# A change to a kernel

A Trainium2 kernel in raw Bass. Each change is traced through the code before it is run; then its result is given, and at the end why.

## The inputs

From the reference program:

~~~python
D_MODEL = 1024
BATCH = 1
SEQ = 256
DEPTH = 2
DEC_BATCH = 8
DEC_SEQ = 4
PAST_LEN = 1024
PAGE_SIZE = 128
HEAD_DIM = 64
MIX_W = D_MODEL
CONV_CH = MIX_W // 4
CONV_WIDTH = 31
ATTN_GROUPS = ((128, 1), (512, 4), (2048, 16))
HEADS_PER_GROUP = (MIX_W - CONV_CH) // 2 // HEAD_DIM // len(ATTN_GROUPS)
ATTN_HEADS = HEADS_PER_GROUP * len(ATTN_GROUPS)
ATTN_W = ATTN_HEADS * HEAD_DIM
ATTN_SCALE = HEAD_DIM ** -0.5
RWKV_HEADS = (MIX_W - CONV_CH - ATTN_W) // HEAD_DIM
RWKV_W = RWKV_HEADS * HEAD_DIM
LORA_DECAY = 64
LORA_AAA = 64
LORA_GATE = 128
LNX_EPS = 64e-5
ROPE_THETA = 10000.0
MEM_TOKENS = 256
XATTN_HEADS = 4
XATTN_HEAD_DIM = D_MODEL // XATTN_HEADS
D_FF = 2816
NORM_EPS = 1e-6
A_COLS = 2 * CONV_CH
B_COLS = 3 * ATTN_W
C_COLS = 3 * RWKV_W + LORA_DECAY + LORA_AAA + LORA_GATE
IN_COLS = A_COLS + B_COLS + C_COLS
F32 = jnp.float32
kernel_name = 'hymba_conv_dilated_rwkv7_macaron_step'
~~~

The reference program's inputs, by name, type and shape:

~~~text
x_prompt: float32 [1, 256, 1024]
x_sample: float32 [8, 4, 1024]
cache_conv: float32 [2, 8, 30, 256]
cache_win1_k: float32 [2, 8, 128, 2, 64]
cache_win1_v: float32 [2, 8, 128, 2, 64]
cache_win2_k: float32 [2, 8, 512, 2, 64]
cache_win2_v: float32 [2, 8, 512, 2, 64]
cache_win3_k: float32 [2, 8, 1024, 2, 64]
cache_win3_v: float32 [2, 8, 1024, 2, 64]
state_shift: float32 [2, 8, 1408]
state_wkv: float32 [2, 8, 6, 64, 64]
cache_mem_k: float32 [2, 8, 256, 4, 256]
cache_mem_v: float32 [2, 8, 256, 4, 256]
mem_prompt: float32 [1, 256, 1024]
ffn1_norm: float32 [2, 1024]
ffn1_w_gate: float32 [2, 1024, 2816]
ffn1_w_up: float32 [2, 1024, 2816]
ffn1_w_down: float32 [2, 2816, 1024]
mix_norm: float32 [2, 1024]
w_in: float32 [2, 1024, 3072]
w_out: float32 [2, 1024, 1024]
conv_w: float32 [2, 31, 256]
conv_b: float32 [2, 256]
conv_ln_g: float32 [2, 256]
conv_ln_b: float32 [2, 256]
rwkv_shift_mix: float32 [2, 1408]
rwkv_w0: float32 [2, 384]
rwkv_w_up: float32 [2, 64, 384]
rwkv_a0: float32 [2, 384]
rwkv_a_up: float32 [2, 64, 384]
rwkv_g_up: float32 [2, 128, 384]
rwkv_k_k: float32 [2, 384]
rwkv_k_a: float32 [2, 384]
rwkv_r_k: float32 [2, 6, 64]
rwkv_lnx_g: float32 [2, 384]
rwkv_lnx_b: float32 [2, 384]
xattn_norm: float32 [2, 1024]
mem_norm: float32 [2, 1024]
xattn_w_q: float32 [2, 1024, 1024]
xattn_w_kv: float32 [2, 1024, 2048]
xattn_w_o: float32 [2, 1024, 1024]
ffn2_norm: float32 [2, 1024]
ffn2_w_gate: float32 [2, 1024, 2816]
ffn2_w_up: float32 [2, 1024, 2816]
ffn2_w_down: float32 [2, 2816, 1024]
final_norm: float32 [1024]
~~~

## The kernel

This version passes the check below. Parts that the changes do not touch are left out, as marked.

~~~python
from contextlib import ExitStack
import numpy as np
import concourse.bass as bass
from concourse import mybir
F32 = mybir.dt.float32
F32R = mybir.dt.float32r
ALU = mybir.AluOpType
ACT = mybir.ActivationFunctionType
AX_X = mybir.AxisListType.X
P = 128
DEPTH, D_MODEL, D_FF = 2, 1024, 2816
TP, DEC_BATCH, DEC_SEQ = 256, 8, 4
TS = DEC_BATCH * DEC_SEQ
T = TP + TS
PAST_LEN = 1024
MEM = 256
KT = D_MODEL // P
FT = D_FF // P
HD = 64
TAPS = 31
HIST = TAPS - 1
GROUPS = ((128, 1), (512, 4), (2048, 16))
G = len(GROUPS)
CACHED = tuple(min(w, PAST_LEN) for w, _ in GROUPS)
ATTN_SCALE, X_SCALE = HD ** -0.5, 256 ** -0.5
NORM_EPS, CONV_EPS, LNX_EPS = 1e-6, 1e-5, 64e-5
HALF_DECAY = 0.5 * float(np.exp(-0.5))
NEG = -1e30
J = 3
LEVELS = (2, 4, 8, 16, 32)
HC = 2 * J * HD
CHUNKS = 7 * 32 + 8
K_BANKS = (1, 2, 3, 6, 0, 7)
V_BANKS = (6, 7, 6, 7, 0, 1, 2, 3)
LORA_AT, NORM_AT, SPREAD_AT = 11, 13, 17
SPREAD_BANKS = (4, 5, 7)
RAW = 6
IN_BANKS = tuple((n + 4) % 7 for n in range(7))
C_LO, C_G, C_K, C_R, C_V = 0, 1, 2, 5, 8
NC_TILES = 11
IN_TILES = 24
IN_SEQ = (10, 11, 12, 13, 14, 15, *range(10), *range(16, IN_TILES))
SLAB = 2048
NSLOT = 4
MEMK_EARLY = 6
K_EARLY = 4
EARLY = KT // 2
# ... lines 48 to 53 stand in the diff
          ("memk", 8), ("memv", 8), ("o", 4), ("ffn2", 33))
UNIT = SLAB // 2
NW = 3
VALUE_ORDER = (4, 5, 0, 1, 2, 3, 6, 7)
CACHES = ("wink", "winv", "memk", "memv")
ORDER = [(_name, _i) for _name, _n in STAGES for _i in range(_n)]
ORDER.remove(("out", 0))
ORDER.insert(ORDER.index(("wink", 0)), ("out", 0))
_first = ORDER.index(("in", 0))
ORDER[_first:_first + IN_TILES // 2] = [("in", _t // 2) for _t in IN_SEQ[::2]]
for _i in range(K_EARLY // 2):
    ORDER.remove(("kv", _i))
    ORDER.insert(ORDER.index(("q", 0)), ("kv", _i))
for _i in range(MEMK_EARLY):
    ORDER.remove(("memk", _i))
    ORDER.insert(ORDER.index(("kv", _i + K_EARLY // 2)) + 1, ("memk", _i))
PARKED = tuple(("memv", _i) for _i in range(4))
PARKED_BEHIND = {("kv", 4): (0, 1, 2), ("kv", 7): (3,)}
for _key in PARKED:
    ORDER.remove(_key)
NSLAB = len(ORDER)
ORDER += PARKED
SLAB_AT = {key: n for n, key in enumerate(ORDER)}
UNITS, NUNIT, UNIT_OF_SLAB = {}, 0, {}
for _n, (_name, _i) in enumerate(ORDER):
    if _name not in CACHES:
        UNITS.setdefault(_name, NUNIT)
        UNIT_OF_SLAB[_n] = NUNIT
        NUNIT += 2
def kv_unit(i):
    return UNIT_OF_SLAB[SLAB_AT["kv", i // 2]] + i % 2
SLAB_OF_UNIT = {u + half: (n, half) for n, u in UNIT_OF_SLAB.items() for half in range(2)}
RUN_ENDS = (UNITS["out"], UNITS["o"], NUNIT)
EXTRA = UNITS["out"] + NW
EXTRA_AT = 16384
ROUNDS = NSLAB // NSLOT
REST = NSLAB - ROUNDS * NSLOT
ARENA = 23910
NSTORE = 9
PAR, NPAR = {}, 0
for _name, _n in (("ffn1", 8), ("mix", 8), ("xattn", 8), ("mem", 8), ("ffn2", 8), ("final", 8), ("conv_w", 2 * TAPS),
                  ("conv_b", 2), ("conv_g", 2), ("conv_beta", 2), ("shift", NC_TILES), ("w0", J), ("a0", J),
                  ("k_k", J), ("k_a", J), ("r_k", J), ("lnx_g", J), ("lnx_b", J), ("state_shift", NC_TILES * 8),
                  ("lora", 2 * J * P)):
    PAR[_name] = NPAR
    NPAR += _n
CON, NCON = {}, 0
for _name, _n in (("ident", P), ("ones", P), ("heads", P), ("turn", P), ("cos", T), ("sin", T), ("mask", 2 * G * TP),
                  ("mask_s", G * (P + TS)), ("ident64", HD), ("level1", 2 * HD), ("levels", len(LEVELS) * HD), ("strict", P), ("upper", P),
                  ("s_masks", 6 * TS), ("s_batch", DEC_BATCH), ("scan", J * T), ("spread", P)):
    CON[_name] = NCON
    NCON += _n
def constants():
    c = np.zeros((P, NCON), np.float32)
    def put(name, a, rows=P):
        a = np.asarray(a, np.float32).reshape(rows, -1)
        c[:rows, CON[name]:CON[name] + a.shape[1]] = a
    i = np.arange(P)
    put("ident", np.eye(P))
    put("ones", np.ones((P, P)))
    put("heads", i[:, None] // HD == i[None] // HD)
    turn = np.zeros((P, P))
    for m in range(P):
        turn[m + 32 if m % HD < 32 else m - 32, m] = -1.0 if m % HD < 32 else 1.0
    put("turn", turn)
    half = HD // 2
    inv = np.power(np.float32(10000.0), -np.arange(half, dtype=np.float32) / np.float32(half)).astype(np.float32)
    pos = np.concatenate([np.arange(TP), np.tile(PAST_LEN + np.arange(DEC_SEQ), DEC_BATCH)]).astype(np.float32)
    ang = (inv[i % half][:, None] * pos[None]).astype(np.float32)
    put("cos", np.cos(ang))
    put("sin", np.sin(ang))
# ... lines 125 to 154 left out
    put("s_batch", i[:TS, None] // DEC_SEQ == np.arange(DEC_BATCH)[None], rows=TS)
# ... lines 156 to 166 left out
    def done(self, ins, name=None):
        if ins is not self.last:
            self.n += 1
            ins.then_inc(self.sem, 1)
            self.last = ins
        if name is not None and self.recording:
            assert self.at.setdefault(name, self.n) == self.n, name
        return ins
# ... lines 175 to 183 left out
    def value(self, l, name):
        return l * self.total + (self.total + (self.known.get(name, 1) if self.known else 1))
# ... lines 186 to 189 left out
def program(nc, x_in, mem_in, stream, small, consts, conv_hist, wkv_in, copies, outs, known=None):
    (y_out, conv_out, kv_out, shift_out, wkv_p_out, wkv_s_out, memk_out, memv_out) = outs
    known = known or {}
    with ExitStack() as ctx:
# ... lines 194 to 210 left out
        con = sb("con", [P, NCON])
# ... lines 212 to 219 left out
        arena = sb("arena", [P, ARENA])
        arena_at = nc.sbuf_base - ARENA * 4
        def c(name, n, rows=P, at=0):
            return con[0:rows, CON[name] + at:CON[name] + at + n]
# ... lines 224 to 302 left out
        tok = take(3, J * P)
        blocks1 = [xs[:, 0:8, :].rearrange("p c t -> p (c t)")[:, i * HC:(i + 1) * HC] for i in range(6)]
        lab, tm, xm, lo, ym, corner = zip(blocks0, blocks1)
        toks = [tok, h_free[:, J + 1:, :].rearrange("p c t -> p (c t)").rearrange("p (k c) -> p k c", k=3)]
# ... lines 307 to 313 left out
        def vsel(b):
            part, at = ((0, 0), (1, 4), (2, 7))[(b >= 4) + (b >= 7)]
            return vsel_parts[part][0:TS, b - at, :]
# ... lines 317 to 319 left out
        tok2 = take(3, J * P)
# ... lines 321 to 325 left out
        vtok = tok[:, 0:2, :].rearrange("p c (g d) -> p c g d", g=G)
        vtok_s = tok[:, 2, :].rearrange("p (g d) -> p g d", g=G)
# ... lines 328 to 349 left out
        pool_done = sem("pool_done")
# ... lines 351 to 364 left out
        TL, VL, SL, PL = (Line(s, known.get(n)) for s, n in ((tensor_done, "t"), (vector_done, "v"), (scalar_done, "s"),
                                                             (pool_done, "p")))
# ... lines 367 to 372 left out
        def _(sp):
            first, gains = CON["turn"], PAR["conv_w"]
# ... lines 375 to 381 left out
            sp.dma_start(con[:, 0:first], consts[:, 0:first]).then_inc(start_landed, 16)
            flat = stream.rearrange("l n p c -> (l n) p c")
            for l in range(DEPTH):
                for n in range(0 if l else 1, NSLAB):
# ... lines 386 to 392 left out
                    if l == 0 and n == NSLOT + 4:
                        sp.dma_start(con[:, first:], consts[:, first:]).then_inc(con_landed, 16)
# ... lines 395 to 398 left out
                        sp.wait_ge(tensor_done, TL.value(l, reader))
                        if i == 3:
                            sp.wait_ge(stored, store_value(l, "memk"))
                        sp.dma_start(parked[i], stream[l, NSLAB + i]).then_inc(parked_landed[i], 16)
                    if n % 5 == 4 and n // 5 < len(copies):
                        src, dst = copies[n // 5]
                        sp.dma_start(dst[l], src[l]).then_inc(copied, 16)
            per = KT // Y_PARTS
            for part in range(Y_PARTS):
                k = slice(part * per, (part + 1) * per)
                sp.wait_ge(vector_done, VL.value(DEPTH - 1, ("final", "h", k.stop - 1)))
                sp.dma_start(y_out[:, k], h[:, k]).then_inc(y_stored, 16)
            sp.wait_ge(copied, 16 * 6 * DEPTH)
            sp.wait_ge(y_stored, 16 * Y_PARTS)
        @block.gpsimd
        def _(pool):
            n_stores = [0]
            def store(dst, src, name):
                pool.dma_start(dst, src).then_inc(stored, 16)
                n_stores[0] += 1
                stores[name] = n_stores[0]
            def presum(l, tag, n):
                for k in range(1, n):
                    pool.wait_ge(scalar_done, SL.value(l, (tag, "sq", k)))
                    if k > 1:
                        pool.wait_ge(pool_done, PL.value(l, (tag, "added", k - 1)))
                    PL.done(nc.gpsimd.tensor_tensor(sq[:, 0, :], sq[:, 0, :], sq[:, k, :], ALU.add), (tag, "added", k))
            pool.sem_inc(pool_done, PL.total)
            nc.gpsimd.memset(hid[:, FT - 1, :], 0.0).then_inc(cleared, 1)
            for l in range(DEPTH):
                n_stores[0] = 0
                PL.begin_layer()
                presum(l, "ffn1", PRESUM["ffn1"])
                if l == 0:
                    pool.wait_ge(con_landed, 48)
                presum(l, "mix", EARLY)
                pool.wait_ge(vector_done, VL.value(l, ("ffn1", "x", KT - 1)))
                pool.wait_ge(tensor_done, TL.value(l, ("ffn1", "down", 1)))
                pool.dma_start(us4[:, :, :, 0:HIST], conv_hist[l]).then_inc(layer_landed, 16)
                pool.wait_ge(vector_done, VL.value(l, "kk_rec"))
                par = par_all[:, l, :]
                def products(tap):
                    for ch in range(2):
                        w = par[:, PAR["conv_w"] + ch * TAPS + tap:PAR["conv_w"] + ch * TAPS + tap + 1]
                        bias = par[:, PAR["conv_b"] + ch:PAR["conv_b"] + ch + 1]
                        out = (prod[:, tap % 2, ch, :] if tap else ycv[:, ch, :])[:, 0:TP]
                        if tap:
                            p_ = nc.gpsimd.tensor_scalar(out, up[:, ch, tap:tap + TP], w, None, ALU.mult)
                        else:
                            p_ = nc.gpsimd.tensor_scalar(out, up[:, ch, tap:tap + TP], w, bias, ALU.mult, ALU.add)
                        PL.done(p_)
                    PL.done(p_, ("products", tap))
                products(0)
                products(1)
                for tap in range(1, POOL_TAPS):
                    if tap + 1 < POOL_TAPS:
                        if tap > 1:
                            pool.wait_ge(pool_done, PL.value(l, ("summed", tap - 1)))
                        products(tap + 1)
                    pool.wait_ge(pool_done, PL.value(l, ("products", tap)))
                    if tap > 1:
                        pool.wait_ge(pool_done, PL.value(l, ("summed", tap - 1)))
                    PL.done(nc.gpsimd.tensor_tensor(ycv[:, :, 0:TP], ycv[:, :, 0:TP], prod[:, tap % 2, :, 0:TP], ALU.add), ("summed", tap))
                pool.wait_ge(scalar_done, SL.value(l, ("u", 1)))
                pool.dma_start(memx, mem_in).then_inc(mem_landed, 16)
                store(conv_out[l, :, :, 0:HIST], up[:, :, TP:TP + HIST], "conv_p")
                store(conv_out[l, :, :, HIST:].rearrange("p a (b t) -> p a b t", b=DEC_BATCH)[:, 0],
                      us4[:, 0, :, DEC_SEQ:], "conv_s0")
                store(conv_out[l, :, :, HIST:].rearrange("p a (b t) -> p a b t", b=DEC_BATCH)[:, 1],
                      us4[:, 1, :, DEC_SEQ:], "conv_s1")
# ... lines 469 to 474 stand in the diff
                pool.wait_ge(scalar_done, SL.value(l, ("in", IN_TILES - 1)))
                store(kv_out[l], qkv[:, G:3 * G, :], "kv")
                pool.wait_ge(vector_done, VL.value(l, ("state", 1)))
                store(wkv_p_out[l], st, "wkv_p")
                pool.wait_ge(vector_done, VL.value(l, "wkv_s"))
                store(wkv_s_out[l], wkv_s, "wkv_s")
                pool.wait_ge(vector_done, VL.value(l, ("x_out", 0)))
                pool.wait_ge(stored, store_value(l, "wkv_s"))
                PL.done(nc.gpsimd.memset(qz, 0.0), "qz_clear")
                presum(l, "xattn", PRESUM["xattn"])
                pool.wait_ge(scalar_done, SL.value(l, ("kx", KT - 1)))
                store(memk_out[l], kx, "memk")
                pool.wait_ge(scalar_done, SL.value(l, ("vx", 7)))
                pool.wait_ge(tensor_done, TL.value(l, "oxs"))
                store(memv_out[l], vx, "memv")
                presum(l, "ffn2", PRESUM["ffn2"])
            assert n_stores[0] == NSTORE
            presum(DEPTH - 1, "final", EARLY)
            pool.wait_ge(stored, 16 * NSTORE * DEPTH)
        def landed(l, n):
            s = n % NSLOT
            per = ROUNDS + (s < REST)
            return slab_landed[s], l * (16 * per) + 16 * (n // NSLOT + 1)
        def raw_unit(u):
            n, half = SLAB_OF_UNIT[u]
            return slots[:, n % NSLOT, half * UNIT:(half + 1) * UNIT]
        def next_unit(u):
            if EXTRA - NW <= u <= EXTRA:
                return u + NW + 1 if u < EXTRA else None
            return u + NW if all(not u < end <= u + NW for end in RUN_ENDS) else None
        def unit_before(u):
            return u - NW - (EXTRA < u <= EXTRA + NW)
        def w_slot(l, u):
            return (l * (NUNIT - 1) + u - (u > EXTRA)) % NW
        def w_halves(l, u):
            if u == EXTRA:
                return w_more
            return w_hi[:, w_slot(l, u), :], w_lo[:, w_slot(l, u), :]
        def next_or_own(l, tag, k):
            return (l - 1, "next") if tag == "ffn1" and k < EARLY else (l, tag)
        def ffn_banks(t):
            return ((4, 5), (6, 3))[t] if t < 2 else ((t % 2) * 2, (t % 2) * 2 + 1)
        def unit_head(u):
            return u // 2
        def sample_out(a):
            return a[:, :, TP:T].rearrange("p (h a) c -> p a h c", a=2)
        def head_columns():
            return bank[4][:, 0:2 * P].rearrange("p (a h c) -> p a h c", a=2, h=4)
        def reached(l, line, name):
            return line.sem, line.value(l, name)
        @block.tensor
        def _(pe):
            pe.sem_inc(tensor_done, TL.total)
            mm = nc.tensor.matmul
            pe.wait_ge(cleared, 1)
            for _ in range(WARM_UP):
                mm(bank[0][:, 0:64], hid[:, FT - 1, 0:P], hid[:, FT - 1, 0:64], start=True, stop=True)
            free = [None] * 8
            for l in range(DEPTH):
                TL.begin_layer()
                def claim(b, released_by):
                    if free[b] is not None:
                        pe.wait_ge(*free[b])
                    free[b] = reached(l, *released_by)
                def arrived(n):
                    if n >= NSLAB:
                        pe.wait_ge(parked_landed[n - NSLAB], 16 * l + 16)
                        return parked[n - NSLAB]
                    pe.wait_ge(*landed(l, n))
                    return slots[:, n % NSLOT, :]
# ... lines 545 to 551 left out
                def sum_squares(tag, n=T, squares=sq):
# ... lines 553 to 556 left out
                    if first > 1:
                        pe.wait_ge(pool_done, PL.value(l, (tag, "added", first - 1)))
# ... lines 559 to 653 left out
                for j in range(J):
# ... lines 655 to 657 left out
                    TL.done(mm(bank[b][:, 0:T], con[r_, CON["spread"]:CON["spread"] + P], kk_rows[r_], start=True, stop=True),
# ... lines 659 to 680 left out
                def token_rows(ct, kind, b):
                    claim(b, (SL, ("tok", ct, kind)))
# ... lines 683 to 685 left out
                    TL.done(i, ("tok", ct, kind))
                def diag_pair(ct, kind, banks):
                    for hh in range(2):
                        claim(banks[hh], (VL, ("diag", ct, 1)) if kind else (SL, ("lab", ct)))
                    for j in range(J):
                        lhs, rhs = (tile(a, j, ct) for a in pair_of[kind])
                        for e in range(2):
                            for hh in range(2):
                                own = slice(e * HD, (e + 1) * HD)
                                if kind == 0 and e == 1:
                                    o = bank[banks[hh]][own, 0:HC].rearrange("p (o c) -> p o c", o=2)[:, :, j * HD:(j + 1) * HD]
                                    r = hh_rows(rhs, hh).rearrange("p (o c) -> p o c", o=2)
                                else:
                                    o = bank[banks[hh]][own, (J + j) * HD:(J + j + 1) * HD]
                                    r = hh_rows(rhs, hh)[:, own]
                                i = mm(o, hh_rows(lhs, hh)[:, own], r, start=True, stop=True)
# ... lines 702 to 730 left out
                def right_sides(ct):
                    claim(6, (SL, ("r", ct)))
                    pe.wait_ge(scalar_done, SL.value(l, ("tok", ct, 2)))
# ... lines 734 to 754 left out
                def outputs_and_state(ct):
# ... lines 756 to 758 left out
                    pe.wait_ge(scalar_done, SL.value(l, ("tok", ct, 1)))
# ... lines 760 to 826 left out
                for kind, src in enumerate((b_p, k_p, None)):
                    claim(2 + kind, (SL, ("tok", 2, kind)))
# ... lines 829 to 831 left out
                    TL.done(i, ("tok", 2, kind))
                claim(5, (SL, ("o", 2)))
                pe.wait_ge(wkv_landed, 16 * l + 16)
                for j in range(J):
                    for b_ in range(DEC_BATCH):
                        col = TP + b_ * DEC_SEQ
                        for hh in range(2):
                            o = 2 * (j * TS + b_ * DEC_SEQ)
                            i = mm(bank[5][hh * HD:(hh + 1) * HD, o:o + 2 * DEC_SEQ].rearrange("p (q t) -> p q t", q=2),
                                   hh_rows(wkv_s[:, j, b_], hh), hh_rows(ar[:, :, j, col:col + DEC_SEQ], hh),
                                   start=j == 0 and b_ == 0, stop=False, skip_group_check=True)
                    if j == J - 1:
                        TL.done(i, "s_r0")
                    else:
                        turn(2 + j)
                def value_rows(ct):
                    n, rows = (P, slice(ct * P, (ct + 1) * P)) if ct < 2 else (TS, slice(TP, T))
                    claim(4, (SL, ("vtok", ct)))
                    for g in range(G):
                        i = nc.tensor.transpose(bank[4][0:n, g * P:(g + 1) * P], qkv[:, 2 * G + g, rows], ident)
                    TL.done(i, ("vtok", ct))
                def conv_mean(ch):
                    if ch == 0:
                        claim(2, (VL, "conv_mean"))
                        pe.wait_ge(vector_done, VL.value(l, "conv_p"))
                        pe.wait_ge(vector_done, VL.value(l, ("conv_s", 1)))
                    i = mm(bank[2][:, 0:T], ones, ycv[:, ch, :], start=ch == 0, stop=ch == 1)
                    if ch:
                        TL.done(i, ("conv", "mean"))
                value_rows(0)
                claim(0, (SL, "s_y"))
                claim(1, (VL, "s_x"))
                for hh in range(2):
                    pe.wait_ge(vector_done, VL.value(l, ("s_masked", hh)))
                for hh in range(2):
                    for j in range(J):
                        s_ = slice(j * TS, (j + 1) * TS)
                        i = mm(bank[0][0:TS, (hh * J + j) * TS:(hh * J + j + 1) * TS], sm[0:TS, hh, 1, s_], sm[0:TS, hh, 2, s_],
                               start=True, stop=True)
                TL.done(i, "s_y")
                turn(4)
                pe.wait_ge(scalar_done, SL.value(l, "s_y"))
                for hh in range(2):
                    for j in range(J):
                        s_ = slice(j * TS, (j + 1) * TS)
                        i = mm(bank[1][0:TS, (hh * J + j) * TS:(hh * J + j + 1) * TS], sm[0:TS, hh, 0, s_], sy[0:TS, hh, s_],
                               start=True, stop=True)
                TL.done(i, "s_xinc")
                value_rows(1)
                claim(6, (SL, ("r", 2)))
                pe.wait_ge(scalar_done, SL.value(l, "s_r0"))
                pe.wait_ge(scalar_done, SL.value(l, ("tok", 2, 2)))
                for j in range(J):
                    o = bank[6][0:TS, j * P:(j + 1) * P]
                    mm(o, tmp_s[:, j * TS:(j + 1) * TS], ident, start=True, stop=False, skip_group_check=True)
                    for hh in range(2):
                        i = mm(o[:, hh * HD:(hh + 1) * HD], sm[0:TS, hh, 3, j * TS:(j + 1) * TS],
                               tok2[0:TS, 2, j * P + hh * HD:j * P + (hh + 1) * HD], start=False, stop=True,
                               skip_group_check=True)
                TL.done(i, ("r", 2))
                turn(5)
                claim(7, (SL, ("u", 2)))
                pe.wait_ge(scalar_done, SL.value(l, ("r", 2)))
                pe.wait_ge(vector_done, VL.value(l, "s_x"))
                for j in range(J):
                    for hh in range(2):
                        s_ = slice(j * P + hh * HD, j * P + (hh + 1) * HD)
                        i = mm(bank[7][0:TS, s_], sm[0:TS, hh, 2, j * TS:(j + 1) * TS], rm2[0:TS, s_], start=True, stop=True)
                TL.done(i, ("u", 2))
                value_rows(2)
                pe.wait_ge(scalar_done, SL.value(l, ("u", 2)))
                for j in range(J):
                    for n in range(2):
                        for hh in range(2):
                            s_ = slice(j * P + hh * HD, j * P + (hh + 1) * HD)
                            oo = state_reads(1)[hh * HD:(hh + 1) * HD, j * DEC_BATCH:(j + 1) * DEC_BATCH]
                            i = mm(oo, tok2[0:TS, 2, s_] if n else um2[0:TS, s_],
# ... lines 909 to 917 stand in the diff
                        for hh in range(2):
                            o, s_ = bank[b][hh * HD:(hh + 1) * HD, :], slice(j * P + hh * HD, j * P + (hh + 1) * HD)
                            if n == 0:
                                mm(o, tok2[0:TS, 0, s_], usel[0:TS, :, s_], start=True, stop=False, skip_group_check=True)
                                continue
                            for part, at in zip(vsel_parts, (0, 4 * HD, 7 * HD)):
                                nb = part.shape[1]
                                i = mm(o[:, at:at + nb * HD], tok2[0:TS, 1, s_], part[0:TS, :, s_], start=False, stop=True,
                                       skip_group_check=True)
                    TL.done(i, ("s_state", j))
                def conv_variance():
                    claim(7, (SL, "conv_std"))
                    pe.wait_ge(scalar_done, SL.value(l, "conv_sq"))
                    for ch in range(2):
                        i = mm(bank[7][:, 0:T], ones, yc2[:, ch, :], start=ch == 0, stop=ch == 1)
                    TL.done(i, ("conv", "var"))
                def ln_mean():
                    for j in range(J):
                        b = (3, 5, 6)[j]
                        claim(b, (VL, ("ln_mu", j)))
                        pe.wait_ge(scalar_done, SL.value(l, ("o", 2)))
                        TL.done(mm(bank[b][:, 0:T], heads, oT[:, j, :], start=True, stop=True), ("ln_mu", j))
                def ln_variance():
                    claim(3, (SL, "ln_std"))
                    pe.wait_ge(scalar_done, SL.value(l, "ln_sq"))
                    for j in range(J):
                        i = mm(bank[3][j * 32:(j + 1) * 32, 0:T], heads[:, HD - 16:HD + 16], tmp_ln[:, j, :], start=True, stop=True)
                    TL.done(i, "ln_var")
                def ln_spread():
                    for j in range(J):
                        b = (7, 4, 5)[j]
                        claim(b, (VL, ("ln_scaled", j)))
                        pe.wait_ge(vector_done, VL.value(l, "ln_rec"))
                        r_ = slice(j * 32, (j + 1) * 32)
                        TL.done(mm(bank[b][:, 0:T], con[r_, CON["spread"]:CON["spread"] + P], ln_rows[r_], start=True, stop=True),
                                ("ln_spread", j))
                conv_mean(0)
                conv_mean(1)
                ln_mean()
                next_states(0)
                conv_variance()
                ln_variance()
                next_states(1)
                ln_spread()
                next_states(2)
                def scores(u):
                    hh, qt = divmod(u, 2)
                    n = (qt + 1) * P
                    r_ = slice(hh * HD, (hh + 1) * HD)
                    for g in range(G):
                        b = (2 * u) % 4 if qt == 0 or g < 2 else (2 * u) % 4 + 1
                        if g == 0 or (g == 2 and qt == 1):
                            claim(b, (VL, ("masked", u, int(g == 2))))
                        o = g * n if (qt == 0 or g < 2) else 0
                        i = mm(bank[b][:, o:o + n], qkv[r_, g, qt * P:(qt + 1) * P], qkv[r_, G + g, 0:n], start=True, stop=True)
                        if (qt == 1 and g == 1) or g == 2:
                            TL.done(i, ("scores", u, int(g == 2)))
                def turn_probs(u):
                    hh, qt = divmod(u, 2)
                    for kt in range(qt + 1):
                        claim(4 + kt, (SL, ("pT", u, kt)))
                        pe.wait_ge(vector_done, VL.value(l, ("probs", u)))
                        for g in range(G):
                            i = nc.tensor.transpose(bank[4 + kt][:, g * P:(g + 1) * P],
                                                    sp_[:, u % 2, g * (qt + 1) * P + kt * P:g * (qt + 1) * P + (kt + 1) * P], ident)
                        TL.done(i, ("pT", u, kt))
                def apply_probs(u):
                    hh, qt = divmod(u, 2)
                    b = 6 + hh
                    claim(b, (SL, ("attn", u)))
                    for g in range(G):
# ... lines 989 to 1100 left out
                def sample_scores(b_):
                    if b_ == 0:
                        pe.wait_ge(vector_done, VL.value(l, ("qx", KT - 1)))
                        claim(4, (SL, ("xexp", 8)))
                    w = arrived(SLAB_AT["memk", b_]).rearrange("p (d m) -> p d m", d=KT)
                    for half in range(2):
                        for hd in range(4):
                            dt = 2 * hd + half
                            i = mm(bank[4][hd * 32:(hd + 1) * 32, 0:MEM], qz[:, dt, b_ * 32:(b_ + 1) * 32], w[:, dt, :],
                                   start=b_ == 0 and half == 0, stop=b_ == DEC_BATCH - 1 and half == 1, skip_group_check=True)
                    TL.done(i, ("slab", SLAB_AT["memk", b_]))
                    if b_ == DEC_BATCH - 1:
# ... lines 1113 to 1141 left out
                for b_ in range(MEMK_EARLY, DEC_BATCH):
                    sample_scores(b_)
# ... lines 1144 to 1165 left out
                def sample_values(batches):
                    for b_ in batches:
                        if b_ == VALUE_ORDER[0]:
                            claim(5, (SL, "oxs"))
                            pe.wait_ge(scalar_done, SL.value(l, ("xpT", 8)))
                        w = arrived(SLAB_AT["memv", b_]).rearrange("p (k c) -> p k c", k=2)
                        for kt in range(2):
                            for hd in range(4):
                                i = mm(bank[5][hd * 32:(hd + 1) * 32, 0:256], pz[:, kt, b_ * P + hd * 32:b_ * P + (hd + 1) * 32],
                                       w[:, kt, hd * 256:(hd + 1) * 256], start=b_ == VALUE_ORDER[0] and kt == 0,
                                       stop=b_ == VALUE_ORDER[-1] and kt == 1, skip_group_check=True)
                        TL.done(i, ("slab", SLAB_AT["memv", b_]))
# ... lines 1178 to 1203 left out
            pe.wait_ge(pool_done, PL.value(l, ("final", "added", EARLY - 1)))
# ... lines 1205 to 1210 left out
        def _(act):
# ... lines 1212 to 1220 left out
            def next_layer(l):
                at = min(l + 1, DEPTH - 1)
                def unit(u):
                    if l == DEPTH - 1:
                        copy(idle[:, u:u + 1], con[:, CON["ones"]:CON["ones"] + 1], ("next", "hi_w", u))
# ... lines 1226 to 1245 left out
            for l in range(DEPTH):
# ... lines 1247 to 1258 left out
                def root(tag, rs_, n):
                    SL.done(fn(warm, con[:, CON["ones"]:CON["ones"] + 1], ACT.Sqrt))
# ... lines 1261 to 1382 left out
                def token_rows(ct, kind, b):
                    act.wait_ge(tensor_done, TL.value(l, ("tok", ct, kind)))
                    copy(toks[ct][:, kind], bank[b][:, 0:J * P], ("tok", ct, kind))
                for ct in range(2):
                    b = 4 * ct + 2
                    act.wait_ge(vector_done, VL.value(l, ("diag", ct, 0)))
                    copy(lab[ct].rearrange("p (h c) -> p h c", h=2), banks8[:, b:b + 2, HC // 2:HC])
                    copy(corner[ct][HD:P].rearrange("p (h c) -> p h c", h=2), banks8[HD:P, b:b + 2, 0:HC // 2], ("lab", ct))
                def level_y(ct, m):
                    r_ = slice(0, P) if m < len(LEVELS) else slice(0, HD)
                    act.wait_ge(tensor_done, TL.value(l, ("y", ct, m)))
                    copy(ym[ct][r_], bank[4 * ct][r_, 0:HC], ("y", ct, m))
                def heads6(a):
                    return a.rearrange("p (h c) -> p h c", h=2 * J)
                def own_blocks(ct):
                    act.wait_ge(vector_done, VL.value(l, ("x", ct, len(LEVELS) - 1)))
                    for e in range(2):
                        own = slice(e * HD, (e + 1) * HD)
                        copy(xfull[ct][own, :, own], heads6(xm[ct])[own])
                def last_block(ct):
                    act.wait_ge(tensor_done, TL.value(l, ("xinc", ct, len(LEVELS))))
                    copy(xfull[ct][0:HD, :, HD:P], heads6(bank[4 * ct + 1][0:HD, 0:HC]), ("xfull", ct))
                def right_sides(ct):
                    act.wait_ge(tensor_done, TL.value(l, ("r", ct)))
                    copy(rm, bank[6][:, 0:J * P], ("r", ct))
                def solved(ct):
                    act.wait_ge(tensor_done, TL.value(l, ("u", ct)))
                    copy(um, bank[7][:, 0:J * P], ("u", ct))
                def outputs(ct):
                    act.wait_ge(tensor_done, TL.value(l, ("o_state", ct)))
                    copy(oT[:, :, ct * P:(ct + 1) * P], bank[4][:, 0:J * P].rearrange("p (j t) -> p j t", j=J), ("o", ct))
                for m in range(len(LEVELS)):
                    level_y(0, m)
                    level_y(1, m)
                    if m == 3:
                        token_rows(0, 2, 2)
                        token_rows(0, 0, 3)
                    elif m == 4:
                        token_rows(0, 1, 2)
                level_y(0, len(LEVELS))
                act.wait_ge(vector_done, VL.value(l, "zeroed"))
                own_blocks(0)
                level_y(1, len(LEVELS))
                last_block(0)
                right_sides(0)
                own_blocks(1)
                last_block(1)
                solved(0)
                token_rows(1, 2, 0)
                outputs(0)
                token_rows(1, 0, 7)
                token_rows(1, 1, 2)
                right_sides(1)
                solved(1)
                outputs(1)
                for kind in range(3):
                    act.wait_ge(tensor_done, TL.value(l, ("tok", 2, kind)))
                    copy(tok2[0:TS, kind], bank[2 + kind][0:TS, 0:J * P], ("tok", 2, kind))
                act.wait_ge(tensor_done, TL.value(l, "s_r0"))
                copy(tmp_s.rearrange("p (g t) -> p g t", t=DEC_SEQ), state_reads(0), "s_r0")
                def value_rows(ct):
                    act.wait_ge(tensor_done, TL.value(l, ("vtok", ct)))
                    if ct < 2:
                        copy(vtok[:, ct], bank[4][:, 0:G * P].rearrange("p (g c) -> p g c", g=G), ("vtok", ct))
                    else:
                        copy(vtok_s[0:TS], bank[4][0:TS, 0:G * P].rearrange("p (g c) -> p g c", g=G), ("vtok", ct))
                value_rows(0)
                act.wait_ge(tensor_done, TL.value(l, "s_y"))
                copy(sy[0:TS], bank[0][0:TS, 0:2 * J * TS].rearrange("p (h c) -> p h c", h=2), "s_y")
                def select(name, dst, src, batches):
                    for b_ in batches:
# ... lines 1454 to 1474 stand in the diff
                act.wait_ge(vector_done, VL.value(l, ("ln_mu", J - 1)))
                SL.done(fn(tmp_ln, oT, ACT.Square), "ln_sq")
                act.wait_ge(tensor_done, TL.value(l, ("conv", "var")))
                SL.done(fn(yc2[:, 0, :], bank[7][:, 0:T], ACT.Sqrt, bias=CONV_EPS, scale=1.0 / 256), "conv_std")
                act.wait_ge(tensor_done, TL.value(l, "ln_var"))
                SL.done(fn(ln_rows, bank[3][0:J * 32, 0:T], ACT.Sqrt, bias=LNX_EPS, scale=1.0 / HD), "ln_std")
                act.wait_ge(vector_done, VL.value(l, "conv_norm"))
                for ch in range(2):
                    SL.done(fn(yc2[:, ch, :], ycv[:, ch, :], ACT.Tanh, scale=0.5, bias=half_beta[:, ch:ch + 1]),
                            "conv_tanh" if ch else None)
                def probs(u):
                    qt = u % 2
                    n = G * (qt + 1) * P
                    act.wait_ge(vector_done, VL.value(l, ("nmax", u)))
                    SL.done(fn(sp_[:, qt, 0:n], sp_[:, qt, 0:n], ACT.Exp, scale=ATTN_SCALE, bias=astat[:, 1, u:u + 1],
                               accum_out=astat[:, 2, u:u + 1]), ("exp", u))
                def turned(u):
                    for kt in range(u % 2 + 1):
                        act.wait_ge(tensor_done, TL.value(l, ("pT", u, kt)))
                        copy(spT[:, u % 2, :, kt, :], bank[4 + kt][:, 0:G * P].rearrange("p (g c) -> p g c", g=G), ("pT", u, kt))
                def attended(u):
                    hh, qt = divmod(u, 2)
                    act.wait_ge(tensor_done, TL.value(l, ("attn", u)))
                    r_ = slice(hh * HD, (hh + 1) * HD)
                    copy(h[r_, 2:2 + G, qt * P:(qt + 1) * P], bank[6 + hh][r_, 0:G * P].rearrange("p (g c) -> p g c", g=G),
                         ("attn", u))
                def memory_squares(tiles):
                    for k in tiles:
                        square("mem", memx, MEM, k, hm)
                probs(0)
                probs(1)
                turned(0)
                act.wait_ge(vector_done, VL.value(l, "rwkv_out"))
                copy(h_hi[:, 0:2, :], h[:, 0:2, :])
                copy(h_hi[:, 5:5 + J, :], h[:, 5:5 + J, :], "mix_hi")
                attended(0)
                probs(2)
                turned(1)
                act.wait_ge(mem_landed, 16 * l + 16)
                memory_squares(range(2))
                attended(1)
                memory_squares(range(2, 4))
                probs(3)
                memory_squares(range(4, 6))
                turned(2)
                memory_squares(range(6, KT))
                attended(2)
                turned(3)
                act.wait_ge(vector_done, VL.value(l, ("nmax", 4)))
                SL.done(fn(ss[0:64], ss[0:64], ACT.Exp, scale=ATTN_SCALE, bias=astat[0:64, 1, 4:5],
                           accum_out=astat[0:64, 2, 4:5]), ("exp", 4))
                attended(3)
                act.wait_ge(tensor_done, TL.value(l, "psn"))
                copy(psn[0:TS], bank[4][0:TS, 0:G * 64].rearrange("p (g c) -> p g c", g=G), "psn")
                act.wait_ge(vector_done, VL.value(l, "p_clear"))
                ps = bank[3][:, 0:G * 64].rearrange("p (g e d h t) -> p g e d h t", g=G, e=2, d=4, h=2)
                copy(p_own[:, :, :, 0:8], bank[3][:, 0:64].rearrange("p (e d c) -> p e d c", e=2, d=4))
                for hh in range(2):
                    copy(p_own[:, :, :, 32 + 4 * hh:32 + 4 * hh + 100:33], ps[:, 1, :, :, hh])
                    for t2 in range(2):
                        o = 160 + 4 * hh + 34 * t2
                        copy(p_own[:, :, :, o:o + 2], ps[:, 2, :, :, hh, 2 * t2:2 * t2 + 2], "psT" if (hh, t2) == (1, 1) else None)
                act.wait_ge(scalar_done, SL.value(l, ("attn", 3)))
                copy(h_hi[:, 2:2 + G, 0:TP], h[:, 2:2 + G, 0:TP], "attn_hi_p")
                def memory_hi(tiles):
                    for k in tiles:
                        act.wait_ge(vector_done, VL.value(l, ("mem", "h", k)))
                        copy(hm_hi[:, k, :], hm[:, k, :], ("mem", "h_hi", k))
                root("mem", mem_rs, MEM)
                memory_hi(range(2))
                act.wait_ge(tensor_done, TL.value(l, "s_out"))
# ... lines 1546 to 1644 left out
        def _(dve):
# ... lines 1646 to 1672 left out
            for l in range(DEPTH):
# ... lines 1674 to 1769 left out
                def shifted(t):
                    dve.wait_ge(scalar_done, SL.value(l, ("in", t)))
                    D(stt(xs[:, t, 0:TP], f_p[:, t, 0:TP], pr("shift", t), xs[:, t, 0:TP], ALU.mult, ALU.add))
                    own = bt(xs[:, t, TP:T])
                    D(stt(own, f_s[:, t, :, 0:DEC_SEQ], pr("shift", t), own, ALU.mult, ALU.add), ("xs", t))
# ... lines 1775 to 1800 left out
                def conv_samples(ch):
# ... lines 1802 to 1806 left out
                    own = ycv[:, ch, TP:T]
                    D(nc.vector.tensor_reduce(own, conv_s[ch].rearrange("p b t k -> p (b t) k"), AX_X, ALU.add))
                    settle()
                    D(ts(own, own, pr("conv_b", ch), None, ALU.add), ("conv_s", ch))
# ... lines 1811 to 1941 left out
                def taps(first, stop):
                    for tap in range(first, stop):
                        settle()
                        for ch in range(2):
                            src = up[:, ch, tap:tap + TP]
                            if tap == POOL_TAPS:
# ... lines 1948 to 1965 left out
                taps(POOL_TAPS, POOL_TAPS + 2)
# ... lines 1967 to 1969 left out
                taps(POOL_TAPS + 2, POOL_TAPS + 4)
# ... lines 1971 to 1973 left out
                def own(g, hh):
                    return qkv[hh * HD:(hh + 1) * HD, g, TP:T].rearrange("p (d e t) -> p e d t", e=2, t=DEC_SEQ)
                def query_rows():
                    dve.wait_ge(pool_done, PL.value(l, "q_clear"))
                    q6 = qbd.rearrange("p g (e d h t) -> p g e d h t", e=2, d=4, h=2)
                    for hh in range(2):
                        r_ = slice(hh * HD, (hh + 1) * HD)
                        for g in range(G):
                            D(cp(q6[r_, g, :, :, hh], own(g, hh)))
                        D(cp(q_own[r_, :, :, 4 * hh:4 * hh + 4], own(0, hh)))
                        D(cp(q_own[r_, :, :, 32 + 4 * hh:32 + 4 * hh + 100:33], own(1, hh)))
                        for t2 in range(2):
                            o = 160 + 4 * hh + 34 * t2
                            D(cp(q_own[r_, :, :, o:o + 2], own(2, hh)[:, :, :, 2 * t2:2 * t2 + 2]),
# ... lines 1988 to 2005 left out
                taps(POOL_TAPS + 4, TAPS)
                settle()
                dve.wait_ge(pool_done, PL.value(l, ("summed", POOL_TAPS - 1)))
# ... lines 2009 to 2118 left out
                for t in range(KT):
# ... lines 2120 to 2123 left out
                    if t == 0:
                        dve.wait_ge(pool_done, PL.value(l, "qz_clear"))
# ... lines 2126 to 2181 left out
        return {"t": (TL.at, TL.per_layer()), "v": (VL.at, VL.per_layer()), "s": (SL.at, SL.per_layer()),
                "p": (PL.at, PL.per_layer()), "stores": stores}
# ... lines 2184 to 2252 left out
def build(nc, arrays, known):
# ... lines 2254 to 2256 left out
    for g in (1, 2, 3):
        for n in "kv":
            size = (CACHED[g - 1] - DEC_SEQ) * P
            dst = nc.dram_tensor(f"out_win{g}{n}", (DEPTH, DEC_BATCH, size), F32, kind="ExternalOutput").ap()
# ... lines 2261 to 2301 left out
~~~

## The check

Each version is built for the chip and then run in the instruction-level simulator with its race detector on. The run must end, and the outputs must be finite and agree with the reference within bounds. A version can fail by a data race, a semaphore race, a deadlock, NaN or inf, wrong values, a read of memory that it has not written, or a refusal by the build. The simulator fills memory that was never written with NaN and refuses most reads of bytes that still belong to an earlier tile.

## Change 1, to the kernel above

~~~diff
--- before.py
+++ after.py
@@ -48,6 +48,7 @@
 PRESUM = {"ffn1": KT - 1, "mix": EARLY, "xattn": KT - 1, "ffn2": KT - 1}
 EARLY_UNITS = 2
 POOL_TAPS = 23
+POOL_SELECTS = 4
 WARM_UP = 12
 Y_PARTS = 4
 STAGES = (("ffn1", 33), ("in", 12), ("wink", 4), ("winv", 4), ("out", 4), ("q", 4), ("kv", 8),
@@ -469,6 +470,10 @@
                 pool.wait_ge(tensor_done, TL.value(l, "s_r0"))
                 PL.done(nc.gpsimd.memset(q_rows, 0.0))
                 PL.done(nc.gpsimd.memset(qbd, 0.0), "q_clear")
+                pool.wait_ge(scalar_done, SL.value(l, ("tok", 2, 2)))
+                for b_ in range(POOL_SELECTS, DEC_BATCH):
+                    own = con[0:TS, CON["s_batch"] + b_:CON["s_batch"] + b_ + 1]
+                    PL.done(nc.gpsimd.tensor_scalar(vsel(b_), tok2[0:TS, 2, :], own, None, ALU.mult), ("v_sel", b_))
                 pool.wait_ge(vector_done, VL.value(l, "shift_out"))
                 store(shift_out[l], shift_o, "shift")
                 pool.wait_ge(vector_done, VL.value(l, "roped"))
@@ -909,9 +914,8 @@
                                    bt(sm[0:TS, hh, 4 + n, j * TS:(j + 1) * TS]), start=False, stop=n == 1, skip_group_check=True)
                 TL.done(i, "s_o")
                 def next_states(j):
-                    for n in "vu":
-                        pe.wait_ge(scalar_done, SL.value(l, (n + "_sel", DEC_BATCH - 1)))
-                    pe.wait_ge(scalar_done, SL.value(l, ("v_sel", 6)))
+                    pe.wait_ge(scalar_done, SL.value(l, ("u_sel", DEC_BATCH - 1)))
+                    pe.wait_ge(pool_done, PL.value(l, ("v_sel", DEC_BATCH - 1)))
                     b = (0, 1, 2)[j]
                     claim(b, (VL, ("s_state", j)))
                     for n in range(2):
@@ -1454,21 +1458,19 @@
                         own = con[0:TS, CON["s_batch"] + b_:CON["s_batch"] + b_ + 1]
                         SL.done(fn(dst(b_), src, ACT.Copy, scale=own), (name, b_))
                 act.wait_ge(scalar_done, SL.value(l, ("tok", 2, 2)))
-                select("v_sel", vsel, tok2[0:TS, 2, :], range(4))
+                select("v_sel", vsel, tok2[0:TS, 2, :], range(2))
                 act.wait_ge(tensor_done, TL.value(l, ("r", 2)))
                 copy(rm2[0:TS], bank[6][0:TS, 0:J * P], ("r", 2))
                 value_rows(1)
-                select("v_sel", vsel, tok2[0:TS, 2, :], range(7, DEC_BATCH))
                 act.wait_ge(tensor_done, TL.value(l, ("u", 2)))
                 copy(um2[0:TS], bank[7][0:TS, 0:J * P], ("u", 2))
+                select("v_sel", vsel, tok2[0:TS, 2, :], range(2, POOL_SELECTS))
                 act.wait_ge(scalar_done, SL.value(l, ("u", 2)))
                 select("u_sel", lambda b_: usel[0:TS, b_, :], um2[0:TS], range(2))
                 act.wait_ge(tensor_done, TL.value(l, "s_o"))
                 for j in range(J):
                     copy(bt(oT[:, j, TP:T]), state_reads(1)[:, j * DEC_BATCH:(j + 1) * DEC_BATCH], ("o", 2) if j == J - 1 else None)
                 value_rows(2)
-                act.wait_ge(pool_done, PL.value(l, ("summed", POOL_TAPS - 1)))
-                select("v_sel", vsel, tok2[0:TS, 2, :], range(4, 7))
                 select("u_sel", lambda b_: usel[0:TS, b_, :], um2[0:TS], range(2, DEC_BATCH))
                 act.wait_ge(vector_done, VL.value(l, "conv_mean"))
                 SL.done(fn(yc2, ycv, ACT.Square), "conv_sq")
~~~

### Trace

1. The diff by hunk.
 - `POOL_SELECTS = 4` is added.
 - Pool, after `"q_clear"`: a wait on scalar `("tok", 2, 2)`, then four `tensor_scalar` writes to `vsel(4..7)`, reading `tok2[0:TS, 2, :]` and a `con` column. `PL` gains four counts per layer.
 - PE `next_states`: two scalar `v_sel` waits (7 and 6) become one pool wait on `("v_sel", 7)`. The scalar wait on `("u_sel", 7)` stays.
 - ACT: `v_sel` 0..3 becomes 0..1, `v_sel` 7 is removed, 2..3 are placed after the `um2` copy, and `v_sel` 4..6 is removed together with the wait on pool `("summed", POOL_TAPS - 1)`. `SL` loses four counts.

2. Coverage and shapes. `vsel(b)` gives part 0 index b for 0..3, part 1 index b-4 for 4..6, and part 2 index 0 for 7. ACT writes 0,1 and then 2,3. Pool runs `range(4, 8)`: 4,5,6,7. All eight are written once per layer. Each output is 32 partitions by 384 elements, and the source `tok2[0:TS, 2, :]` is 32 by 384. The scalar is `con[0:32, one column]`, a [P,1] pointer.

3. Legality on Pool. `tensor_scalar(out, in, w, None, ALU.mult)` already runs there in `products`, in the same form. `vsel`, `tok2` and `con` are all SBUF, so the rule that GpSimd cannot reach PSUM is not touched. PE already reads Pool-written elementwise results, as in `sq[:, 0, :]` from `presum`. Start partition 0 is used throughout.

4. Has `con` landed for Pool? `s_batch` lies after `turn`, in the second `con` transfer. Pool executes `pool.wait_ge(con_landed, 48)` at l == 0, before the convolution. Nothing printed writes `con` later.

5. RAW on `tok2`. ACT writes it in `copy(tok2[0:TS, kind], ..., ("tok", 2, kind))`. Kind 2 is the last of the three, and Pool waits on that completed value. The relocated ACT selects 2..3 follow `act.wait_ge(scalar_done, ... ("tok", 2, 2))`, so they are ordered too.

6. Can the next layer overwrite `tok2` while Pool still reads it? PE waits on pool `("v_sel", 7)` in `next_states(0)`, and the next layer's `tok` copies depend on later PE work. That orders the Pool reads before the overwrite.

7. PE reads. `next_states` reads `usel` and all three `vsel` parts. ACT is strict FIFO, and `("u_sel", 7)` comes after `v_sel` 0..3 in `SL`, so a count reaching it includes them. The Pool count for 7 is reached only after 4, 5 and 6 have incremented. All eight are covered for j = 0, 1 and 2.

8. Counts. `PL.done` names 4..7 once per layer, and both layers add the same number, so `assert self.at.setdefault(...)` holds. `SL` and `PL` are separate maps, so equal name tuples do not collide. Whether an omitted line still waits on scalar `v_sel` cannot be told; both printed users were changed.

9. Is there a cycle? Pool stops for `("tok", 2, 2)`. ACT reaches it after `outputs(1)`, waiting on tensor `("tok", 2, 2)`, which PE issues before `"s_r0"`. Pool has already waited on `"s_r0"`, so the new wait adds only one ACT copy. DVE's `query_rows` needs `"q_clear"`, incremented before the new block. Pool's later waits on `shift_out` and `roped` are unchanged. PE needs the Pool selects only in `next_states`, and ACT reaches tok(2,2) without that. No cycle appears.

10. The removed wait. On ACT, `summed(22)` stood before `v_sel` 4..6, which suggests that part 1 shares bytes with Pool's convolution scratch. `prod` as sliced holds 2 × 2 × 288 = 1152 elements if its rows are T wide, and part 1 holds 3 × 384 = 1152. The declarations are left out, but the sizes fit. `u_sel` 2..7 also followed this wait, though `u_sel` 0..1 preceded it. No printed line puts `usel` in Pool scratch. `conv_sq` reads `ycv` behind `"conv_mean"`, and PE's mean waited on `"conv_p"`, after DVE's own wait on `summed`.

11. Is that overwrite ordered on Pool? The last reader is `summed(22)`, reading `prod[:, 0, :, 0:TP]`; the new writer is `vsel(4)`, on partitions 0..31. No pool_done wait stands between them, while the tap loop does wait before `products(tap + 1)` overwrites a half read by `summed(tap - 1)`. This is the serious question. The Trainium skill says a Q7 core begins instruction N+1 once its share of N is finished, and that the hazard is reading partitions that another core wrote. Partitions 0..15 and 16..31 stay with cores 0 and 1 in both instructions, and this is a write after a read. Each core has consumed the sum's inputs before it starts the later instruction. Two memsets also lie between, behind waits on `("u", 1)` and `"s_r0"`. The hazard therefore closes by per-core order. A checker that demands a semaphore even here would report a race.

12. Pool's earlier writes into those bytes. `products(22)` wrote half 0 and was waited on before `summed(22)`. `products(21)` was waited on as well. No write-after-write hazard stays open.

13. `vsel(7)`. ACT formerly wrote it after `value_rows(1)`, hence after PE's `"s_xinc"`; now Pool may write it right after tok(2,2). Is part 2 busy then? Its placement is left out. The old place resembles filler while PE computes `("u", 2)`, and the new code puts `v_sel` 2..3 in about that gap. The PE work for chunks 0 and 1 precedes tok(2,2), so scratch such as `rm` or `um` would be free. No printed line shows a conflict.

14. ACT's relocated 2..3 write part 0 later than before. PE reads come after `("u_sel", 7)`, and no printed instruction reuses part 0 between the two positions.

15. Weighing. Values, counts, operand rules and progress all hold. The riskiest new access is Pool's write to part 1 over the last sum's operand, closed by each core's order over its own partitions, without a semaphore. The second risk is the earlier write of `vsel(7)` into unseen storage. A data race is the likely failure if either does not hold; the printed lines lean moderately towards a pass.

Verdict before the run: it passes the check (chance of passing: 58 in 100).

### Result

The version failed with a data race.

~~~text
RaceCondition: Single-core race (core 0)
WRITE(arena) without proper synchronization with prior op READ(arena) which is Pool instruction #84, but this WRITE is only synchronized with Pool instructions through #83.
Prior Instruction I-751 :  PL TensorTensor wait:S[pool_done]>=172 out=[dt.float32@arena_set+22182:[[23910, 128], [288, 2], [1, 256]]] in=[dt.float32@arena_set+22182:[[23910, 128], [288, 2], [1, 256]], dt.float32@arena_set+22758:[[23910, 128], [288, 2], [1, 256]]] op=AluOpType.add  update:S[pool_done]++1
Current Instruction I-761 :  PL TensorScalarPtr wait:S[scalar_done]>=871 out=[dt.float32@arena_set+22758:[[23910, 32], [1, 384]]] in=[dt.float32@arena_set+18246:[[23910, 32], [1, 384]], dt.float32@con_set+4068:[[5064, 32], [1, 1]]] op0=AluOpType.mult reverse0=False op1=AluOpType.bypass reverse1=False apply_transpose=False is_tensor_scalar_addr=False is_scalar_tensor_tensor=False is_tensor_tensor_scan=False negate_second_output=False  update:S[pool_done]++1
~~~

## Trying a fix

Step 11 names the pair: I-751 is `("summed", 22)`, Pool #84, reading from 22758; I-761 is `vsel(4)`, writing there. Its waits reach only #83, so per-core order does not count. The Pool block needs the completion wait that the change deleted from ACT.

~~~diff
--- before.py
+++ after.py
@@ -472,4 +472,5 @@
                 PL.done(nc.gpsimd.memset(qbd, 0.0), "q_clear")
                 pool.wait_ge(scalar_done, SL.value(l, ("tok", 2, 2)))
+                pool.wait_ge(pool_done, PL.value(l, ("summed", POOL_TAPS - 1)))
                 for b_ in range(POOL_SELECTS, DEC_BATCH):
                     own = con[0:TS, CON["s_batch"] + b_:CON["s_batch"] + b_ + 1]
~~~

The wait counts #84 before `vsel(4)` starts and stands ahead of all four Pool selects. It awaits an earlier instruction of the same engine, so it closes no cycle, and it adds no increment or storage. `vsel(5)` and `vsel(6)` end at 22758 + 1152 = 23910, the arena's end, and are covered too. The remaining risk is `vsel(7)`, whose unseen storage may still have a reader at its earlier position. Chance of passing: 77 in 100.

The patched version passed the check.

The run confirms that the wait cures the reported race, adds no deadlock, and that the check finds no conflict at the earlier `vsel(7)`; the patched version was not run on a chip. The message places only `vsel(4)`; that `vsel(5)` and `vsel(6)` follow it up to 23910 is inferred from the sizes, since the declaration is left out. It keeps every move of the change and gives up only a possible overlap of the Pool selects with the unfinished last sum. A wait on `"q_clear"` in the same place would also count the sum, but would order the two memsets too.

## Why change 1 failed

The rule, from the message, is that Pool program order alone does not order a write after an earlier Pool read: the later instruction must stand behind an explicit drain of Pool or a wait that counts the earlier one's completion, either directly or through another engine that waited for it. Before the change ACT's wait on `("summed", POOL_TAPS - 1)` stood ahead of `vsel` 4..6.

A chip is likely not harmed: both operands start at partition 0, so cores 0 and 1 serve partitions 0..31 in both instructions, and the Trainium skill's GPSIMD Engine Reference says that each core starts the next instruction once its share of the last is finished.

The trace in hindsight. Step 11 went wrong. It noted that "No pool_done wait stands between them", then closed the pair: "The hazard therefore closes by per-core order." That argument concerns the chip, whereas the check is a race detector. The step even wrote that a checker demanding a semaphore "would report a race", but did not settle which kind this one is. Step 15 repeats the closure "by each core's order over its own partitions, without a semaphore", and the verdict rests on it.

The printed code pointed to the answer. Pool waits on its own `pool_done` for `("summed", tap - 1)` before `products(tap + 1)` overwrites the `prod` half that this sum read: a write after a read on one engine, with both operands starting at partition 0. Step 11 cited that wait without drawing the conclusion.

Step 10 also saw that the removed ACT wait probably guarded these bytes. The change put nothing in its place on Pool.

Step 13's worry over the earlier `vsel(7)` is no fault that the check finds, since the patched version keeps that write and passes.

To carry over. When a write moves to the engine that last read the bytes and its old cross-engine wait is dropped, look for an explicit drain of that engine behind the reader, or for a wait that counts the reader's completion: on that engine's own semaphore, or on one of another engine that has waited for the reader. On Pool this detector does not accept program order for a write after a read, even where each Q7 core keeps to its own partitions.
